# A change to a kernel

A Trainium2 kernel in raw Bass. Each change is traced through the code before it is run; then its result is given, and at the end why.

## The inputs

From the reference program:

~~~python
D_MODEL = 1024
BATCH = 1
SEQ = 256
DEPTH = 1
D_MIX = 512
N_BRANCH = 3
GLA_HEADS = 4
GLA_DK = 64
GLA_DV = 128
GLA_RANK = 16
GLA_TAU = 16.0
GLA_CHUNK = 64
POOL_WINDOWS = (2, 4, 8, 16)
POOL_GROUPS = 4
POOL_GC = D_MIX // POOL_GROUPS
MOBA_HEADS = 8
MOBA_DH = D_MIX // MOBA_HEADS
MOBA_BLOCK = 256
MOBA_TOPK = 3
MOBA_QBLOCK = 128
D_FF = -(-8 * D_MODEL // (3 * 256)) * 256
EPS = 1e-6
NEG = -1e30
IN_SIZES = (GLA_HEADS * GLA_DK, GLA_HEADS * GLA_DK, GLA_HEADS * GLA_DV, GLA_RANK,
            GLA_HEADS * GLA_DV, D_MIX, D_MIX, D_MIX, D_MIX, N_BRANCH * D_MODEL)
D_IN = sum(IN_SIZES)
D_FF_2 = 2816
HEAD_DIM = 64
NSA_HEADS = 8
NSA_KV_GROUPS = 2
NSA_HPG = NSA_HEADS // NSA_KV_GROUPS
CMP_BLOCK = 32
CMP_STRIDE = 16
CMP_HIDDEN = 256
SEL_BLOCK = 64
SEL_TOP_N = 16
SEL_Q_BLOCK = 64
WINDOW = 512
WIN_Q_BLOCK = 128
FOX_HEADS = 8
FOX_Q_BLOCK = 128
MEM_LEN = 256
MEM_HEADS = 4
MEM_HEAD_DIM = D_MODEL // MEM_HEADS
NUM_BUCKETS = 32
MAX_DISTANCE = 128
RMS_EPS = 1e-6
def setup_inputs(seed=0):
    out = dict(first_inputs(seed))
    for name, value in second_inputs(seed + 1).items():
        if name != "x":
            out[name + "_2"] = value
    return out
def setup_inputs(seed=0):
    import zlib
    import numpy as np
    out = dict(_drawn_inputs(seed))
    spreads = {}
    factors = {'gla_b_g': 2.933,
     'ffn1_norm_2': 8.0,
     'mix_norm_2': 8.0,
     'cmp_pos_k_2': 8.0,
     'cmp_pos_v_2': 3.42,
     'mem_q_norm_2': 8.0,
     'mem_kv_norm_2': 8.0,
     'ffn2_norm_2': 23.991,
     'final_norm_2': 8.378}
    for name, (base, spread) in spreads.items():
        noise = np.random.default_rng([zlib.crc32(name.encode()), seed]).standard_normal(out[name].shape)
        drawn = base * np.exp(spread * noise) if base else spread * noise
        out[name] = __import__('jax').numpy.asarray(drawn.astype(out[name].dtype))
    for name, factor in factors.items():
        out[name] = (out[name] * factor).astype(out[name].dtype)
    return out
~~~

## The kernel

This version passes the check below. Parts that the changes do not touch are left out, as marked.

~~~python
import itertools
from contextlib import ExitStack
import numpy as np
import concourse.bass as bass
from concourse import mybir
F32 = mybir.dt.float32
F32R = mybir.dt.float32r
U8 = mybir.dt.uint8
ALU = mybir.AluOpType
ACT = mybir.ActivationFunctionType
AX = mybir.AxisListType.X
NEG = -1e30
EPS = 1e-6
T = 256
D = 1024
FF = 2816
UNIT = 1024
NRAW = 4
# ... lines 19 to 21 left out
AHEAD = 2
# ... lines 23 to 72 left out
def unit_plan():
    units, chunks, at, held = [], {}, 0, []
    for name, weight, cols, rows in weight_chunks():
        n = len(cols) * (2 if isinstance(weight, tuple) else 1)
        kt = min(rows // 128, max(1, UNIT // n))
# ... lines 78 to 90 left out
C_ID, C_CM, C_INV, C_ROW, C_RST = 0, 128, 512, 576, 577
C_ALL = 577 + 256
def constants():
# ... lines 94 to 107 left out
    parts = []
# ... lines 109 to 113 left out
    alibi = np.concatenate(parts, 1)
    hot = np.zeros((33, 512), f)
# ... lines 116 to 126 left out
N_COLS = sum(w for _, w in COLS.values())
# ... lines 128 to 130 left out
        self.sem, self.n, self.value = sem, 0, {}
    def did(self, *key):
        self.n += 1
        if Signal.counting:
            self.value[key] = self.n
        assert self.value[key] == self.n, (self.sem.name, key)
        return self.sem, 1
    def at(self, *key):
        return self.sem, self.value.get(key, 0) if Signal.counting else self.value[key]
class Landing:
    def __init__(self, sem, times=1):
        self.sem, self.times = sem, times
    def at(self):
        return self.sem, 16 * self.times
# ... lines 145 to 147 left out
    def wait_ge(self, sem, value):
        if self.seen.get(sem.name, 0) < value:
            self.seen[sem.name] = value
            self.e.wait_ge(sem, value)
# ... lines 152 to 157 left out
class Banks:
# ... lines 159 to 163 left out
    def take(self, ring, *key):
        first, n = (0, 4) if ring == "big" else (4, 4)
# ... lines 166 to 170 left out
    def tile(self, *key):
        return self.tiles[self.where.get(key, (4, 1))[0]]
    def first(self, *key):
# ... lines 174 to 182 left out
    def out(self, *key):
        b, n = self.where.get(key, (4, 0))
        return self.sem_out[b], n
    def emptied(self, *key):
        return self.sem_out[self.where.get(key, (4, 0))[0]], 1
class Split:
    def __init__(self, hi, lo, first, ready, second=None, both=None):
        self.hi, self.lo, self.first, self.ready, self.second, self.both = hi, lo, first, ready, second, both
    def of(self, f, n):
        hi, lo, first = self.second if self.second and f >= 4 else (self.hi, self.lo, self.first)
        return hi[:, first + f:first + f + n, :], lo[:, first + f:first + f + n, :]
    def h(self, k):
        return self.of(k, 1)[0][:, 0, :]
    def l(self, k):
# ... lines 197 to 203 stand in the diff
            **{f"cq{h}": ("b", "n5") for h in range(4)}}
for _n in range(6):
    PRODUCTS[f"gt{_n}"] = ("a", "n0")
for _n in range(4):
    PRODUCTS[f"gg{_n}"] = ("a", "n3")
for _n in range(2):
    for _name, _of in (("br0", "gla"), ("br1", "pool"), ("br2", "yc"), ("wo", "mixed"), ("up1", "ofox"), ("up0", "onsa"),
                       ("mo", "y"), ("co", "co"), ("f0dn", "f0"), ("f1dn", "f1"), ("f2dn", "f2")):
        PRODUCTS[f"{_name}{_n}"] = ("a", _of)
for _n in range(NCH):
    for _name, _of in (("f0", "n1"), ("f1", "n2"), ("f2", "n6")):
# ... lines 215 to 221 stand in the diff
    STEPS[f"first{_i}"], STEPS[f"second{_i}"] = 2, 3 if _i == 5 else 4
for _i in range(3):
    for _n in range(NCH):
        STEPS[f"turn{_i}_{_n}"] = 5
THEN = {"fox": ("sel", 0), "sel": ("win", 2)}
def order(chunks, n_units):
# ... lines 228 to 232 left out
    def tick():
        for name in list(left):
            yield "step", name, 0, 0
            left[name] -= 1
            n, ahead = THEN.get(name, (None, 0))
# ... lines 238 to 247 left out
    def do(name):
        yield "do", name, 0, 0
    def product(name, mid={}, end_first=False, ahead=0, open_end=False, lead=AHEAD):
        for j, u in enumerate(chunks[name]):
            yield from split_to(u + lead)
            if j in mid:
                yield from mid[j]()
            yield "unit", name, j, u
            if end_first and u == chunks[name][-1]:
                yield "end", name, 0, 0
            yield from tick()
            if u == chunks[name][-1]:
                yield from split_to(u + ahead)
        if not end_first and not open_end:
            yield "end", name, 0, 0
    def at_once(name):
        def mid():
            spawn(name)
            yield from tick()
        return mid
    def ffn(i, first=0):
# ... lines 269 to 275 stand in the diff
            yield from split_to(u + AHEAD)
# ... lines 277 to 286 stand in the diff
    yield from do("begin")
    yield from do("first_unit")
    split[0] = 1
    yield from do("load_x0")
# ... lines 291 to 293 left out
    mid = {1: "quarter0_2", 3: "squares0_0", 4: "squares0_1"}
# ... lines 295 to 312 left out
        yield from product(name, ahead=AHEAD + 1 if name in ("gr", "mv") else 0, lead=AHEAD + 1 if name == "pu" else AHEAD)
# ... lines 314 to 364 left out
    yield from drain("fox")
# ... lines 366 to 369 left out
    yield from product("up00")
    spawn("y_first")
# ... lines 372 to 382 stand in the diff
    yield from do("row3")
    yield from woven(("f2gu0", "f2gu1"), {1: at_once("second6")}, {"f2gu0": "turn2_0", "f2gu1": "turn2_1"})
    yield from ffn(2, 2)
    yield from product("f2dn0", {10: drain})
# ... lines 387 to 390 left out
def build(nc, io):
    with ExitStack() as ctx:
        def sem(name):
            return ctx.enter_context(nc.semaphore(name))
# ... lines 395 to 408 left out
        hT = fix.new("hT", [128, 2, 8, T], F32R)
        hT_hi, hT_lo = hT[:, 0], hT[:, 1]
        raw = [fix.new(f"raw{i}", [128, UNIT]) for i in range(NRAW)]
        fix.off += (hT.manual_sbuf_range[0] - fix.off) % 512
        whi, wlo = ({}, {}), ({}, {})
# ... lines 414 to 418 left out
        cst = fix.new("cst", [128, C_ALL])
        cols = fix.new("cols", [128, N_COLS])
        row = fix.new("row", [128, D])
# ... lines 422 to 431 left out
        ident = cst[:, C_ID:C_ID + 128]
# ... lines 433 to 438 left out
        gv, gr = m1.new("gv", [128, 2, 512]), m1.new("gr", [128, 2, 512])
        mq, mk = m1.new("mq", [128, 4, T]), m1.new("mk", [128, 4, T])
        mv = m1.new("mv", [128, 2, 512])
        pu = m1.new("pu", [128, 4, 16 + T])
        gqk_off = m1.off
        gqk = m1.new("gqk", [128, 4, T])
# ... lines 445 to 449 left out
        msk = m1.new("msk", [128, 8, 128], U8)
        wg2 = m1.new("wg2", [128, 256], off=acc_off + 5120)
        wpl = m1.new("wpl", [128, 4, 128])
        g1T = m1.new("g1T", [128, 256], off=acc_off + 4096)
        gnw = m1.new("gnw", [128, 128])
# ... lines 455 to 458 left out
        memT = m1.new("memT", [128, 8, T], off=r2 + 16384)
# ... lines 460 to 468 left out
        alibi = m1.new("alibi", [128, 8 * 384], off=r2 + 16384)
# ... lines 470 to 526 left out
        hot = m2.new("hot", [128, 512], off=onsa.manual_sbuf_range[0])
# ... lines 528 to 572 left out
        psum = ctx.enter_context(nc.psum_tensor("ps", [128, 8, 512], F32))
        banks = [psum[:, i, :] for i in range(8)]
        ps = Banks(banks, [sem(f"bank{i}_full") for i in range(8)], [sem(f"bank{i}_out") for i in range(8)])
        s_raw = [sem(f"weights_landed{i}") for i in range(NRAW)]
        s_out = sem("output_stored")
        signals = []
        def signal(name):
            signals.append(Signal(sem(name)))
            return signals[-1]
        w_hi, w_lo, used = signal("weights_upper"), signal("weights_lower"), signal("unit_multiplied")
        x_hi, x_lo, x_new = signal("features_upper"), signal("features_lower"), signal("x_updated")
        squared, sums, root_v, root = signal("squares"), signal("sums_of_squares"), signal("root_var"), signal("root")
        polish, diag_v, wide_r = signal("root_polish"), signal("root_diagonal"), signal("root_across")
        ones_set, expo_set, warm = signal("ones_set"), signal("exponent_set"), signal("first_table")
        gated = signal("gates_mixed")
# ... lines 588 to 593 stand in the diff
        peak, expd, recip = signal("row_peaks"), signal("row_exponentials"), signal("row_reciprocals")
        normed = signal("rows_normalised")
        fox_g = signal("fox_biases")
        fox_a, fox_v, nsa_v, nsa_a = (signal(n) for n in ("fox_activations", "fox_decay", "nsa_small", "nsa_gelu"))
        tbl_v, kv_v, mem_v, mem_a = (signal(n) for n in ("table_row", "kv_scaled", "mem_small", "mem_exponentials"))
# ... lines 599 to 608 stand in the diff
        units, chunks, _ = unit_plan()
        plan = list(order(chunks, len(units)))
        ends = {name: chunks[name][-1] for name in chunks}
        loaded = {u: PRODUCTS[name][0] != "a" for name in chunks for u in chunks[name]}
        def slot(ws, u):
            return ws[loaded[u]][u % NSPL]
        class Norm:
# ... lines 616 to 619 left out
            def wide(self, p=128, n=2):
                return split_tokens(self.rT[0:p, :].unsqueeze(1).to_broadcast([p, n, T]))
        def on_bank(tag):
            return lambda k: ps.out("x", tag, k // 2)
# ... lines 624 to 630 stand in the diff
        parts["pool"] = Split(br_hi, br_lo, 4, on_bank("pool"))
        parts["yc"] = Split(yc_hi, yc_lo, 0, lambda k: ps.out("moba", "values", 1))
        parts["mixed"] = Split(hT_hi, hT_lo, 4, on_bank("mixed"), (br_hi, br_lo, 0))
# ... lines 634 to 639 left out
        norms = [Norm(i, f"n{i}", memx if i == 4 else x) for i in range(7)]
# ... lines 641 to 647 left out
            return {0: 2, 4: 4, 5: 2}.get(i, 3)
        def before_root(i):
            return {4: 2}.get(i, 0)
# ... lines 651 to 656 stand in the diff
                yield from ()
            return task
        def later(work, n=1):
            def task():
                for _ in range(n):
                    yield
                work()
            return task
        def score_pairs(name, qb):
            lower, upper = ((0, 2, 4, 6), (1, 3, 5, 7)) if name in ("moba", "fox") else ((0, 1, 2, 3), (4, 5, 6, 7))
# ... lines 667 to 705 left out
        def tensor(q):
# ... lines 707 to 710 left out
            def unit(name, j, u):
                kind, of = PRODUCTS[name]
                xs, ids = parts[of], chunks[name]
# ... lines 714 to 725 stand in the diff
                if u == 0:
                    for k in range(kt):
                        q.wait_ge(*x_hi.at("n0", "feature", k))
                        q.wait_ge(*w_hi.at(u, k))
# ... lines 730 to 732 left out
                        q.wait_ge(*xs.ready(k))
# ... lines 734 to 736 left out
                        q.wait_ge(*w_lo.at(u, k))
# ... lines 738 to 740 left out
                    r.then_inc(*used.did(u))
                    return
                if u == 1:
                    q.wait_ge(*xs.ready(kt - 1))
                    for k in range(kt):
                        q.wait_ge(*w_hi.at(u, k))
# ... lines 747 to 799 left out
                elif kind == "d":
                    for f in range(n // 128):
                        o, c = out[f], slice(128 * f, 128 * f + 128)
                        for k in range(kt):
                            e.matmul(o[:, :], hi[:, k, c], xs.hl(k0 + k), start=first and k == 0, stop=False,
# ... lines 805 to 810 stand in the diff
                        e.matmul(o, hi[:, k, :], in_turn(xs.h(k)), start=k == 0, stop=False)
                        e.matmul(o, lo[:, k, :], in_turn(xs.h(k)), start=False, stop=False)
                        r = e.matmul(o, hi[:, k, :], in_turn(xs.l(k)), start=False, stop=k == kt - 1)
                if name != "f2dn1" or j < len(ids) - 2:
                    r.then_inc(*used.did(u))
            def last_units(j, last, u, kt, n, k0, out, xs):
# ... lines 817 to 828 left out
                if j == last:
# ... lines 830 to 832 left out
                    rest = ps.take("big", "last_columns")
                    q.wait_ge(*ps.empty("last_columns"))
                    of(u - 1, k0 - kt, 1, 256, n, rest[:, 0:256], True).then_inc(*used.did(u - 1))
# ... lines 836 to 852 left out
            def across(i):
# ... lines 854 to 856 left out
                q.wait_ge(*ps.empty("across", i))
                for t in range(2):
                    r = e.matmul(s[:, 128 * t:128 * t + 128], ones[:, :], diag[:, t, :], start=True, stop=True)
                r.then_inc(*ps.filled("across", i))
            def rest(i):
                for _ in range(gaps(i)):
                    yield
                if i != 5:
                    across(i)
            def gla():
# ... lines 867 to 875 stand in the diff
                    yield
                for pr in range(2):
# ... lines 878 to 948 left out
            def together(name, score, value, ready, values_ready):
# ... lines 950 to 958 left out
                def values(qb):
# ... lines 960 to 964 left out
                    for f in range(4):
                        for k in range(qb + 1):
                            for half_ in range(2):
                                h = 2 * f + half_
                                r = e.matmul(s[64 * half_:64 * half_ + 64, 128 * f:128 * f + 128], value(h, k),
                                             PTs[qb][:, h * (qb + 1) + k, :], start=f == 0 and k == 0, stop=k == qb,
# ... lines 971 to 979 stand in the diff
                if name == "moba":
                    yield
# ... lines 982 to 1005 left out
            def fox():
# ... lines 1007 to 1124 left out
            def gf_tokens():
# ... lines 1126 to 1165 left out
            def first(i):
# ... lines 1167 to 1176 left out
            def y_half(n):
                turned("y", 4 * n, 4, lambda t: y2[:, t, 512 * n:512 * n + 512], lambda t: gated.at("y", 0, n, t))
            def new(i, n):
                half(i, n)
            run(q, unit=unit,
                do={"begin": begin,
                    **{f"new{i}_{n}": lambda i=i, n=n: new(i, n) for i in (1, 2) for n in range(2)}},
                tasks={"gla": gla, "pool": pool, "moba": moba, "fox": fox, "cmp": cmp, "sel": lambda: selected(0, "sel"),
                       "win": lambda: selected(1, "win"), "rel": rel_bias,
# ... lines 1186 to 1192 stand in the diff
        def scalar(q):
            e = q.e
            def split(u):
                if u >= NSPL:
# ... lines 1197 to 1203 stand in the diff
                    if tag in given:
                        p2 = given[tag][0][:, f:f + 2, :]
                        q.wait_ge(*given[tag][1][f // 2].at())
                    else:
                        p2 = ps.tile("x", tag, f // 2)[:, :].rearrange("p (i t) -> p i t", i=2)
                        q.wait_ge(*ps.full("x", tag, f // 2))
                        if tag == "co":
                            p2, hi = in_order(ps.tile("x", tag, f // 2)[:, :]), split_tokens(hi)
                    if scale is None:
                        e.activation(hi, p2, ACT.Copy).then_inc(*x_hi.did(tag, f // 2))
                    else:
                        if tag != "n0":
                            q.wait_ge(*land["cols"].at())
                        e.activation(hi[:, 0, :], p2[:, 0, :], ACT.Identity, scale=weight_of(tag, scale, f))
                        e.activation(hi[:, 1, :], p2[:, 1, :], ACT.Identity,
                                     scale=weight_of(tag, scale, f + 1)).then_inc(*x_hi.did(tag, f // 2))
            def first_unit():
                hi, _ = parts["n0"].of(0, 2)
                q.wait_ge(*land["xT0"].at())
                for k in range(2):
                    e.activation(hi[:, k, :], xT[:, k, :], ACT.Identity, scale=xT_at[:, k:k + 1]).then_inc(*x_hi.did("n0", "feature", k))
# ... lines 1225 to 1227 left out
                    else:
                        q.wait_ge(*land["raw0"].at())
                    e.activation(slot(whi, 0)[:, w], raw[0][:, w], ACT.Copy).then_inc(*w_hi.did(0, c))
            def half(i, n):
                upper(norms[i].dst, 4 * n, 4, norms[i].name)
            def square(out, in_, accum, *key, scale=1.0):
                if squared.n:
                    q.wait_ge(squared.sem, squared.n)
# ... lines 1236 to 1240 left out
            def rows_out(name, out):
                m = norm_of(name)
                for t in range(2):
                    o = out[:, t, :]
                    q.wait_ge(*used.at(ends[name]))
# ... lines 1246 to 1251 stand in the diff
                    q.wait_ge(*used.at(ends[name]))
                    q.wait_ge(*root.at(m.i))
                    e.activation(out[:, t, :], ps.tile(name, t)[:, :], ACT.Sigmoid,
                                 scale=m.r[:, t:t + 1]).then_inc(*ps.emptied(name, t))
# ... lines 1256 to 1258 left out
            def out_gr():
                for t in range(2):
                    q.wait_ge(*used.at(ends["gr"]))
                    q.wait_ge(*root.at(0))
                    e.activation(gr[:, t, :], ps.tile("gr", t)[:, :], ACT.Silu,
                                 scale=norms[0].r[:, t:t + 1]).then_inc(*ps.emptied("gr", t))
            def out_rms(i, name, n):
                ss = small("all", 4, "rms", i, "ss")
                for t in range(2):
                    q.wait_ge(*used.at(ends[name]))
# ... lines 1269 to 1423 left out
            def gf_tokens():
                yield
                q.wait_ge(*ps.full("gf_tokens"))
                e.activation(gf[:, :, :], ps.tile("gf_tokens")[:, 0:64].rearrange("p (t c) -> p t c", t=2),
                             ACT.Sigmoid).then_inc(*ps.emptied("gf_tokens"))
            def back(i):
# ... lines 1430 to 1437 left out
                s, mx, total = ps.tile("mem", "scores", h), small("m2", 2, "mem", "peak", h), small("m2", 2, "mem", "sums", h)
# ... lines 1439 to 1447 left out
                e.activation(PT_hi[:, h, :, :], ps.tile("mem", "turned", h)[:, :].rearrange("p (i t) -> p i t", i=4),
                             ACT.Copy).then_inc(*mem_a.did("upper", h))
                yield
                upper("co", 2 * h, 2)
            def first(i):
# ... lines 1453 to 1484 left out
            def standard_deviation(t):
                q.wait_ge(*squared.at("end", 1, 2 * t))
                q.wait_ge(*end_v.at("mean", t))
                e.activation(small("end", 1, "deviation", t), es[:, 2 + 2 * t:3 + 2 * t], ACT.Sqrt, scale=1.0 / D,
                             bias=small("end", 1, "mean", t)).then_inc(*end_a.did("deviation", t))
            def end_first():
# ... lines 1491 to 1495 left out
            def end():
# ... lines 1497 to 1501 left out
                for t in range(2):
                    q.wait_ge(*end_v.at("root", t))
                    q.wait_ge(*end_v.at("first", t))
                    q.wait_ge(*used.at(chunks["f2dn1"][-3]))
                    e.activation(xe[:, t, 0:512], xrow[:, t, :], ACT.Identity,
# ... lines 1507 to 1513 stand in the diff
            for n in range(4):
                ended[f"gg{n}"] = lambda n=n: sigmoids(f"gg{n}", gg[:, :, 512 * n:512 * n + 512])
# ... lines 1516 to 1525 left out
            run(q, split=split, end=ended,
                do={"begin": begin, "first_unit": first_unit,
                    **{f"quarter0_{n}": lambda n=n: upper("n0", 2 * n, 2, norms[0].name) for n in range(1, 4)},
                    **{f"squares0_{n}": lambda n=n: squares0(n) for n in range(2)}, **{f"back{i}": lambda i=i: back(i) for i in range(4)},
                    **{f"new{i}_{n}": lambda i=i, n=n: new(i, n) for i in (1, 2) for n in range(2)},
                    "end": end},
# ... lines 1532 to 1538 stand in the diff
            e = q.e
# ... lines 1540 to 1547 stand in the diff
                          else ps.tile("x", tag, f // 2)[:, :].rearrange("p (i t) -> p i t", i=2))
                    hi, lo = parts[tag].of(f, 2)
                    if tag == "co":
                        p2, hi, lo = in_order(ps.tile("x", tag, f // 2)[:, :]), split_tokens(hi), split_tokens(lo)
                    q.wait_ge(*x_hi.at(tag, f // 2))
                    if scale is None:
                        r = e.tensor_tensor(lo, p2, hi.bitcast(F32), ALU.subtract)
                    else:
                        for i in range(2):
                            r = e.scalar_tensor_tensor(
                                out=lo[:, i, :], in0=p2[:, i, :], scalar=weight_of(tag, scale, f + i),
                                in1=hi[:, i, :].bitcast(F32), op0=ALU.mult, op1=ALU.subtract)
                    r.then_inc(*(x_lo.did(tag, f // 2) if tag in given else ps.emptied("x", tag, f // 2)))
            def first_unit():
                hi, lo = parts["n0"].of(0, 2)
                for k in range(2):
                    q.wait_ge(*x_hi.at("n0", "feature", k))
                    e.scalar_tensor_tensor(out=lo[:, k, :], in0=xT[:, k, :], scalar=xT_at[:, k:k + 1], in1=hi[:, k, :].bitcast(F32),
                                           op0=ALU.mult, op1=ALU.subtract).then_inc(*(x_lo.did("n0", 0) if k else x_lo.did("n0", "first")))
                    c, w = pieces(0)[k]
                    q.wait_ge(*w_hi.at(0, c))
                    e.tensor_tensor(slot(wlo, 0)[:, w], raw[0][:, w], slot(whi, 0)[:, w].bitcast(F32),
                                    ALU.subtract).then_inc(*w_lo.did(0, c))
# ... lines 1571 to 1595 left out
            def across(i):
                q.wait_ge(*ps.full("across", i))
                e.tensor_copy(norms[i].rT[:, :], ps.tile("across", i)[:, 0:T]).then_inc(*ps.emptied("across", i))
            def rest(i):
                root_sum(i)
                for _ in range(before_root(i)):
                    yield
                rstd(norms[i].r, 2, "all", i)
                if i == 5:
                    q.wait_ge(*root.at(5))
                    e.tensor_scalar(small("m2", 2, "mem", "scale"), norms[5].r, 1.0 / 16, None, ALU.mult).then_inc(*mem_v.did("scale"))
                    return
                diagonal(i)
                for _ in range(gaps(i) - before_root(i)):
                    yield
                across(i)
            def kept(name, out, scale=1.0, n=2):
                m = norm_of(name)
                for i in range(n):
                    p2, o = in_order(ps.tile(name, i)[:, :]), split_tokens(out[:, 2 * i:2 * i + 2, :])
                    q.wait_ge(*used.at(ends[name]))
                    q.wait_ge(*ps.out("across", m.i))
                    if scale == 1.0 or name == "qk" and i == 0:
                        r = e.tensor_tensor(o, p2, m.wide(), ALU.mult)
                    else:
                        for f in range(2):
# ... lines 1622 to 1627 stand in the diff
                q.wait_ge(*ps.out("across", m.i))
                e.tensor_tensor(split_tokens(out[0:n, :].unsqueeze(1)), in_order(ps.tile(name, 0)[0:n, 0:T]), m.wide(n, 1),
                                ALU.mult).then_inc(*ps.emptied(name, 0))
            def out_gr():
                for t in range(2):
                    g4 = gr[:, t, :].rearrange("p (h d) -> p h d", h=4)
                    q.wait_ge(*ps.out("gr", t))
                    q.wait_ge(*land["gnw"].at())
                    e.tensor_tensor(g4, g4, gnw[:, :].unsqueeze(1).to_broadcast([128, 4, 128]),
                                    ALU.mult).then_inc(*gr_v.did(t))
                e.memset(pu[:, :, 0:16], 0.0).then_inc(*pu_z.did())
            def out_pu():
                for i in range(2):
                    p2 = in_order(ps.tile("pu", i)[:, :])
                    q.wait_ge(*used.at(ends["pu"]))
                    q.wait_ge(*ps.out("across", 0))
                    e.tensor_tensor(split_tokens(pu[:, 2 * i:2 * i + 2, 16:272]), p2, norms[0].wide(),
                                    ALU.mult).then_inc(*ps.emptied("pu", i))
            def out_mixed(name, i, n, key, gate, out, tmp, last):
                for t in range(2):
                    gsl = gate[:, t, 1024 * i + 512 * n:1024 * i + 512 * n + 512]
                    o = out[:, t, 512 * n:512 * n + 512]
                    q.wait_ge(*used.at(ends[name]))
# ... lines 1651 to 2049 left out
            def back(i):
                hi, lo, whole, _ = backs[i]
                q.wait_ge(*mem_a.at("back", i))
                e.tensor_tensor(lo, whole, hi.bitcast(F32), ALU.subtract).then_inc(*mem_v.did("back", i))
# ... lines 2054 to 2060 left out
                e.tensor_reduce(mx, ps.tile("mem", "scores", h)[:, :].rearrange("p (i t) -> p i t", i=2), AX,
                                ALU.max).then_inc(*mem_v.did("max", h))
# ... lines 2063 to 2070 left out
                e.tensor_tensor(cP[:, :, h, :], cP[:, :, h, :], spread(rec, 256), ALU.mult).then_inc(*normed.did("mem", h))
                yield
                q.wait_ge(*mem_a.at("upper", h))
                e.tensor_tensor(PT_lo[:, h, :, :], ps.tile("mem", "turned", h)[:, :].rearrange("p (i t) -> p i t", i=4),
                                PT_hi[:, h, :, :].bitcast(F32), ALU.subtract).then_inc(*ps.emptied("mem", "turned", h))
                yield
                lower("co", 2 * h, 2)
            def first(i):
# ... lines 2079 to 2084 left out
            def end_first():
# ... lines 2086 to 2089 left out
                    e.tensor_tensor(xrow[:, t, :], x[:, t, 0:512], row[:, 0:512], ALU.mult).then_inc(*end_v.did("first", t))
            def end():
# ... lines 2092 to 2156 left out
                q.wait_ge(*end_v.at("root", 1))
                for i in (1, 2):
                    q.wait_ge(*end_v.at("added", i))
# ... lines 2160 to 2166 stand in the diff
            for n in range(2):
                for i in range(3):
                    ended[f"br{i}{n}"] = lambda i=i, n=n: out_mixed(
# ... lines 2170 to 2185 left out
            run(q, split=split, end=ended,
                do={"begin": begin, "first_unit": first_unit,
                    **{f"quarter0_{n}": lambda n=n: lower("n0", 2 * n, 2, norms[0].name) for n in range(1, 4)},
                    "sum0": lambda: sum_of(0), "sum1": lambda: sum_of(1), **{f"back{i}": lambda i=i: back(i) for i in range(4)},
                    **{f"new{i}_{n}": lambda i=i, n=n: half(i, n) for i in (1, 2) for n in range(2)},
# ... lines 2191 to 2197 stand in the diff
        def gpsimd(q):
            e = q.e
            def power(y, total, n, mean, stage, *key):
# ... lines 2201 to 2205 left out
            def rest(i):
                q.wait_ge(*sums.at(i))
                power(norms[i].r, norms[i].s2, 2, 1.0 / D, "all", i)
                for _ in range(gaps(i)):
                    yield
# ... lines 2211 to 2272 left out
        def sync(q):
            e = q.e
            def load(name, out, in_):
                e.dma_start(out, in_).then_inc(land[name].sem, 16)
# ... lines 2277 to 2294 left out
            def row2():
# ... lines 2296 to 2383 left out
            def end():
# ... lines 2385 to 2392 left out
            for i in range(4):
# ... lines 2394 to 2400 left out
                for c, sem in enumerate((land["raw0"].sem, s_raw[0])):
                    src = bass.AP(tensor=io["wflat"].tensor, offset=off + n * c, ap=[[2 * n, 128], [1, n]])
                    e.dma_start(raw[0][:, n * c:n * c + n], src).then_inc(sem, 16)
# ... lines 2404 to 2406 left out
                split(0)
            def load_x(t):
# ... lines 2409 to 2415 stand in the diff
                tasks={"memory": memory, "moba": moba, "rel": rel_bias, "decay": decay, "cmp": across_halves, "w1": load_w1})
        Signal.counting = True
# ... lines 2418 to 2440 left out
def lay_out(inputs):
    arrays = {n: np.ascontiguousarray(inputs[n]) for n in _RAW}
    units, chunks, total = unit_plan()
    flat = np.empty(total, np.float32)
    for name, weight, cols, rows in weight_chunks():
# ... lines 2446 to 2454 left out
    cols = np.zeros((128, N_COLS), np.float32)
# ... lines 2456 to 2468 left out
def kernel(**inputs):
# ... lines 2470 to 2473 left out
    io = {n[3:]: nc.dram_tensor(n, a.shape, mybir.dt.from_np(a.dtype), kind="ExternalInput").ap()
          for n, a in arrays.items()}
    io["out"] = nc.dram_tensor("out", (1, T, D), F32, kind="ExternalOutput").ap()
# ... lines 2477 to 2479 left out
~~~

## The check

Each version is built for the chip and then run in the instruction-level simulator with its race detector on. The run must end, and the outputs must be finite and agree with the reference within bounds. A version can fail by a data race, a semaphore race, a deadlock, NaN or inf, wrong values, a read of memory that it has not written, or a refusal by the build. The simulator fills memory that was never written with NaN and refuses most reads of bytes that still belong to an earlier tile.

## Change 1, to the kernel above

~~~diff
--- before.py
+++ after.py
@@ -197,7 +197,7 @@
         return self.of(k, 1)[1][:, 0, :]
     def hl(self, k):
         return self.both[:, :, k, :].rearrange("p s (a b) -> p s b a", a=2)
-PRODUCTS = {"qk": ("b", "n0"), "g1": ("s", "n0"), "gv": ("a", "n0"), "gr": ("a", "n0"), "pu": ("b", "n0"),
+PRODUCTS = {"qk": ("b", "n0"), "g1": ("k", "n0"), "gv": ("a", "n0"), "gr": ("a", "n0"), "pu": ("b", "n0"),
             "mq": ("b", "n0"), "mk": ("b", "n0"), "mv": ("a", "n0"), "qf": ("b", "n3"), "kf": ("b", "n3"),
             "vf": ("a", "n3"), "gf": ("s", "n3"), "kv": ("b", "n3"), "qn": ("b", "n3"), "ksw": ("b", "n3"),
             "vsw": ("a", "n3"), "mkv0": ("b", "n4"), "mkv1": ("b", "n4"), "mkv2": ("a", "n4"), "mkv3": ("a", "n4"),
@@ -215,7 +215,7 @@
         PRODUCTS[f"{_name}gu{_n}"] = ("d", _of)
 NORMS = ("norm_mix_pre", "norm_ffn_pre", "ffn1_norm_2", "mix_norm_2", "mem_kv_norm_2", "mem_q_norm_2", "ffn2_norm_2")
 STEPS = {"gla": 26, "pool": 5, "moba": 14, "fox": 10, "decay": 5, "cmp": 11, "sel": 10, "win": 10, "mixed_first": 3, "mixed_second": 2, "rel": 17, "memory": 20, "w1": 15,
-         "gf_tokens": 2, "y_first": 1, "y_second": 1, **{f"mem{h}": 4 for h in range(4)}, "end_first": 2}
+         "gf_tokens": 2, "y_first": 1, "y_second": 2, **{f"mem{h}": 4 for h in range(4)}, "end_first": 2}
 for _i in range(7):
     STEPS[f"rest{_i}"] = 4
 for _i in (3, 5, 6):
@@ -269,7 +269,7 @@
         for c in range(first, NCH):
             yield from product(f"f{i}gu{c}")
             spawn(f"turn{i}_{c}")
-    def woven(halves, mid={}, then={}, ahead=0):
+    def woven(halves, mid={}, then={}, ahead=0, end_first=()):
         n = len(chunks[halves[0]]) // 2
         for i, (name, j) in enumerate((name, j) for first in (0, n) for name in halves for j in range(first, first + n)):
             u = chunks[name][j]
@@ -277,10 +277,12 @@
             if i in mid:
                 yield from mid[i]()
             yield "unit", name, j, u
+            if j == 2 * n - 1 and name in end_first:
+                yield "end", name, 0, 0
             yield from tick()
             if u == chunks[halves[1]][-1]:
                 yield from split_to(u + ahead)
-            if j == 2 * n - 1:
+            if j == 2 * n - 1 and name not in end_first:
                 yield "end", name, 0, 0
                 if name in then:
                     spawn(then[name])
@@ -372,11 +374,11 @@
     yield from product("up01")
     yield from drain()
     spawn("y_second")
-    yield from woven(("mo0", "mo1"), {i + 2: lambda i=i: do(f"back{i}") for i in range(4)}, then={"mo0": "first5"})
+    yield from woven(("mo0", "mo1"), {i + 4: lambda i=i: do(f"back{i}") for i in range(2)}, then={"mo0": "first5"})
     yield from drain()
-    yield from woven(("cq0", "cq1"), {1: at_once("second5")}, {"cq0": "mem0", "cq1": "mem1"})
+    yield from woven(("cq0", "cq1"), {1: at_once("second5")}, {"cq0": "mem0", "cq1": "mem1"}, end_first=("cq1",))
     for h in (2, 3):
-        yield from product(f"cq{h}", end_first=True)
+        yield from product(f"cq{h}", {} if h == 3 else {i: lambda i=i: do(f"back{i + 2}") for i in range(2)}, end_first=h == 3)
         spawn(f"mem{h}")
     yield from woven(("co0", "co1"), then={"co0": "first6"})
     yield from drain()
@@ -588,6 +590,7 @@
         silu, hid_v, hid_h, hid_l = (signal(n) for n in ("ffn_silu", "ffn_product", "ffn_upper", "ffn_lower"))
         hid_s, hid_g, half_root = signal("ffn_second_parts"), signal("ffn_gate_scaled"), signal("root_halved")
         rms_v = signal("rms_product")
+        g1_s, g1_v = signal("g1_second_half"), signal("g1_scaled")
         gla_a, gla_v = signal("gla_activations"), signal("gla_elementwise")
         pool_g, pool_v = signal("pool_windows"), signal("pool_difference")
         gr_a, gr_v, pu_z = signal("gate_silu"), signal("gate_scaled"), signal("pool_margin")
@@ -599,10 +602,11 @@
         end_v, end_a = signal("end_products"), signal("end_scaled")
         part_done = signal("last_product_parts")
         land = {n: Landing(sem("l_" + n)) for n in (
-            "raw0", "xT0", "xT1", "xT2", "xT3", "memT", "x0", "x1", "ident", "cst", "cols", "msk", "wg2", "wpl", "gnw", "row", "alibi", "row2", "pos0", "pos1", "hot",
+            "raw0", "xT0", "xT1", "xT2", "xT3", "memT", "x0", "x1", "ident", "cst", "cols", "msk", "wpl", "gnw", "row", "alibi", "row2", "pos0", "pos1", "hot",
             "tbl", "w2k0", "w2k1", "w2v", "mem", "decays", "dec0", "dec1", "scr", "row3", "ck_out",
             "cv_out", "ck", "cv")}
         land["kvx"] = Landing(sem("l_kvx"), 2)
+        land["wg2"] = Landing(sem("l_wg2"), 2)
         land["wide"] = Landing(sem("l_wide"), 4)
         land.update({f"rel{i}": Landing(sem(f"l_rel{i}"), 2) for i in range(2)})
         land.update({f"w1{i}": Landing(sem(f"l_w1{i}"), 4) for i in range(2)})
@@ -624,7 +628,7 @@
         def on_lower(tag):
             return lambda k: x_lo.at(tag, k // 2)
         parts = {f"n{i}": Split(hT_hi, hT_lo, 0, on_bank(f"n{i}"), both=hT) for i in range(7)}
-        parts["n0"] = Split(hT_hi, hT_lo, 0, lambda k: x_lo.at("n0", k // 2) if k else x_lo.at("n0", "first"))
+        parts["n0"] = Split(hT_hi, hT_lo, 0, lambda k: x_lo.at("n0", k // 2) if k else x_lo.at("n0", "first"), both=hT)
         parts["n4"] = Split(n4_hi, n4_lo, 0, on_lower("n4"))
         given = {"n0": (xT, [land[f"xT{i}"] for i in range(4)]), "n4": (memT, [land["memT"]] * 4)}
         parts["gla"] = Split(br_hi, br_lo, 0, on_bank("gla"))
@@ -651,6 +655,15 @@
         def pieces(u):
             _, k, n, _ = units[u]
             return [(c, slice(n * c, n * c + n)) for c in range(k)] if u < NFIRST else [(0, slice(0, k * n))]
+        def both_parts(u):
+            _, k, n, _ = units[u]
+            return slot(whi, u)[:, 0:2 * k * n].rearrange("p (k n) -> p k n", n=2 * n)
+        def part_of(u, i):
+            n = units[u][2]
+            return both_parts(u)[:, :, n * i:n * i + n]
+        def raw_of(u):
+            _, k, n, _ = units[u]
+            return raw[u % NRAW][:, 0:k * n].rearrange("p (k n) -> p k n", n=n)
         def once(work):
             def task():
                 work()
@@ -714,12 +727,12 @@
                 _, kt, n, k0 = units[u]
                 hi = slot(whi, u)[:, 0:kt * n].rearrange("p (k n) -> p k n", n=n)
                 lo = slot(wlo, u)[:, 0:kt * n].rearrange("p (k n) -> p k n", n=n)
-                n_out = {"a": 2, "b": n // 256, "d": n // 128, "s": 1}[kind]
+                n_out = {"a": 2, "b": n // 256, "d": n // 128, "s": 1, "k": 1}[kind]
                 if j == 0:
                     for i in range(n_out):
                         ps.take("big", name, i)
                         q.wait_ge(*ps.empty(name, i))
-                    if kind == "s":
+                    if kind in "sk":
                         ps.turn["big"] += 1
                 out = [ps.tile(name, i) for i in range(n_out)]
                 first, last = j == 0, j == len(ids) - 1
@@ -805,6 +818,9 @@
                                      skip_group_check=True)
                             r = e.matmul(o[:, 0:256], lo[:, k, c], in_turn(xs.h(k0 + k)), start=False,
                                          stop=last and k == kt - 1, skip_group_check=True)
+                elif kind == "k":
+                    for k in range(kt):
+                        r = e.matmul(out[0][0:2 * n, :], both_parts(u)[:, k, :], xs.hl(k), start=k == 0, stop=k == kt - 1)
                 else:
                     o = out[0][0:n, 0:T]
                     for k in range(kt):
@@ -867,9 +883,9 @@
                 s = ps.take("small", "gla_logits")
                 q.wait_ge(*ps.empty("gla_logits"))
                 q.wait_ge(*land["wg2"].at())
-                q.wait_ge(*ps.out("g1", 0))
+                q.wait_ge(*g1_v.at())
                 for f in range(2):
-                    r = e.matmul(s[:, 256 * f:256 * f + 256], wg2[0:16, 128 * f:128 * f + 128], g1T[0:16, :],
+                    r = e.matmul(s[:, 256 * f:256 * f + 256], wg2[0:32, 128 * f:128 * f + 128], g1T[0:32, :],
                                  start=True, stop=True)
                 r.then_inc(*ps.filled("gla_logits"))
                 for _ in range(6):
@@ -971,9 +987,12 @@
                                              skip_group_check=True, tile_position=(0, 64 * half_))
                     r.then_inc(*ps.filled(name, "values", qb))
                 scores(0, 0)
-                yield
+                if name != "fox":
+                    yield
                 scores(1, 0)
                 yield
+                if name == "fox":
+                    yield
                 scores(1, 1)
                 yield
                 yield
@@ -1186,7 +1205,7 @@
                        "memory": memory, "gf_tokens": gf_tokens, **{f"mem{h}": lambda h=h: mem_head(h) for h in range(4)},
                        "mixed_first": later(lambda: mixed_half(0), 2),
                        "mixed_second": later(lambda: mixed_half(1)),
-                       "y_first": once(lambda: y_half(0)), "y_second": once(lambda: y_half(1)),
+                       "y_first": once(lambda: y_half(0)), "y_second": later(lambda: y_half(1)),
                        "rest0": lambda: rest(0), "rest1": lambda: rest(1), "rest2": lambda: rest(2),
                        "first3": once(lambda: first(3)), "first5": once(lambda: first(5)), "first6": once(lambda: first(6)),
                        "second3": lambda: second(3), "second5": lambda: second(5), "second6": lambda: second(6)})
@@ -1197,7 +1216,10 @@
                     q.wait_ge(*used.at(u - NSPL))
                 for c, w in pieces(u):
                     q.wait_ge(s_raw[u % NRAW], 16 * (u // NRAW + 1))
-                    e.activation(slot(whi, u)[:, w], raw[u % NRAW][:, w], ACT.Copy).then_inc(*w_hi.did(u, c))
+                    if u == ends["g1"]:
+                        e.activation(part_of(u, 0), raw_of(u), ACT.Copy).then_inc(*w_hi.did(u, c))
+                    else:
+                        e.activation(slot(whi, u)[:, w], raw[u % NRAW][:, w], ACT.Copy).then_inc(*w_hi.did(u, c))
             def upper(tag, f0, n, scale=None):
                 for f in range(f0, f0 + n, 2):
                     hi, _ = parts[tag].of(f, 2)
@@ -1246,6 +1268,10 @@
                     q.wait_ge(*root.at(m.i))
                     e.activation(o, ps.tile(name, t)[:, 0:o.shape[-1]], ACT.Identity,
                                  scale=m.r[:, t:t + 1]).then_inc(*ps.emptied(name, t))
+            def out_g1():
+                q.wait_ge(*used.at(ends["g1"]))
+                e.activation(g1T[0:32, :].rearrange("p (a j) -> p a j", a=2),
+                             ps.tile("g1", 0)[0:32, 256:512].rearrange("p (j a) -> p a j", a=2), ACT.Copy).then_inc(*g1_s.did())
             def sigmoids(name, out):
                 m = norm_of(name)
                 for t in range(2):
@@ -1507,7 +1533,7 @@
                                  scale=small("end", 1, "r", t)).then_inc(*end_a.did(t))
                 q.wait_ge(*end_a.at(1))
                 e.dma_start(io["out"].rearrange("a (k p) d -> p (a k) d", p=128)[:, 1, 0:512], xe[:, 1, 0:512]).then_inc(s_out, 16)
-            ended = {"gv": lambda: rows_out("gv", gv), "gr": out_gr, "mv": lambda: rows_out("mv", mv),
+            ended = {"gv": lambda: rows_out("gv", gv), "g1": out_g1, "gr": out_gr, "mv": lambda: rows_out("mv", mv),
                      "vf": lambda: rows_out("vf", vf), "vsw": out_vsw}
             for n in range(6):
                 ended[f"gt{n}"] = lambda n=n: sigmoids(f"gt{n}", gates[:, :, 512 * n:512 * n + 512])
@@ -1532,7 +1558,7 @@
                 tasks={"gla": gla, "pool": pool, "moba": moba, "fox": lambda: together("fox"), "decay": once(decay), "cmp": cmp, "sel": lambda: together("sel"), "win": lambda: together("win"), "memory": memory,
                        "gf_tokens": gf_tokens, **{f"mem{h}": lambda h=h: mem_head(h) for h in range(4)},
                        "mixed_first": later(lambda: upper("mixed", 0, 4), 2), "mixed_second": later(lambda: upper("mixed", 4, 4)),
-                       "y_first": once(lambda: upper("y", 0, 4)), "y_second": once(lambda: upper("y", 4, 4)), "end_first": end_first,
+                       "y_first": once(lambda: upper("y", 0, 4)), "y_second": later(lambda: upper("y", 4, 4)), "end_first": end_first,
                        "first3": lambda: first(3), "first5": lambda: first(5), "first6": lambda: first(6),
                        "second3": lambda: second(3), "second5": lambda: second(5), "second6": lambda: second(6), **turns})
         def vector(q):
@@ -1540,8 +1566,11 @@
             def split(u):
                 for c, w in pieces(u):
                     q.wait_ge(*w_hi.at(u, c))
-                    e.tensor_tensor(slot(wlo, u)[:, w], raw[u % NRAW][:, w], slot(whi, u)[:, w].bitcast(F32),
-                                    ALU.subtract).then_inc(*w_lo.did(u, c))
+                    if u == ends["g1"]:
+                        e.tensor_tensor(part_of(u, 1), raw_of(u), part_of(u, 0).bitcast(F32), ALU.subtract).then_inc(*w_lo.did(u, c))
+                    else:
+                        e.tensor_tensor(slot(wlo, u)[:, w], raw[u % NRAW][:, w], slot(whi, u)[:, w].bitcast(F32),
+                                        ALU.subtract).then_inc(*w_lo.did(u, c))
             def lower(tag, f0, n, scale=None):
                 for f in range(f0, f0 + n, 2):
                     p2 = (given[tag][0][:, f:f + 2, :] if tag in given
@@ -1622,6 +1651,14 @@
                             r = e.scalar_tensor_tensor(out=o[:, f], in0=p2[:, f], scalar=scale, in1=m.wide()[:, f],
                                                        op0=ALU.mult, op1=ALU.mult)
                     r.then_inc(*ps.emptied(name, i))
+            def sum_g1():
+                g = g1T[0:32, :].rearrange("p (a j) -> p a j", a=2)
+                q.wait_ge(*used.at(ends["g1"]))
+                q.wait_ge(*g1_s.at())
+                e.tensor_tensor(g, ps.tile("g1", 0)[0:32, 0:256].rearrange("p (j a) -> p a j", a=2), g, ALU.add).then_inc(*ps.emptied("g1", 0))
+                q.wait_ge(*ps.out("g1", 0))
+                q.wait_ge(*ps.out("across", 0))
+                e.tensor_tensor(g1T[0:32, :], g1T[0:32, :], norms[0].rT[0:32, :], ALU.mult).then_inc(*g1_v.did())
             def few(name, n, out):
                 m = norm_of(name)
                 q.wait_ge(*used.at(ends[name]))
@@ -2160,7 +2197,7 @@
                 q.wait_ge(*used.at(chunks["f2dn1"][-3]))
                 e.scalar_tensor_tensor(out=xe[:, 1, 512:1024], in0=x[:, 1, 512:1024], scalar=of_token("r", 1), in1=row[:, 512:1024],
                                        op0=ALU.mult, op1=ALU.mult).then_inc(*end_v.did("second", 1))
-            ended = {"qk": lambda: kept("qk", gqk, 0.125), "g1": lambda: few("g1", 16, g1T), "gr": out_gr, "pu": out_pu,
+            ended = {"qk": lambda: kept("qk", gqk, 0.125), "g1": sum_g1, "gr": out_gr, "pu": out_pu,
                      "mq": lambda: kept("mq", mq, 0.125), "mk": lambda: kept("mk", mk), "qf": lambda: kept("qf", qf, 0.125),
                      "kf": lambda: kept("kf", kf), "gf": lambda: few("gf", 32, gfT), "kv": out_kv,
                      "qn": lambda: kept("qn", qn, 0.125), "ksw": out_ksw}
@@ -2191,7 +2228,7 @@
                     "end": end},
                 tasks={"gla": gla, "pool": pool, "moba": moba, "fox": fox, "decay": once(decay), "cmp": cmp, "sel": lambda: selected(0, "sel"), "win": lambda: selected(1, "win"), "rel": rel_bias, "memory": memory,
                        **{f"mem{h}": lambda h=h: mem_head(h) for h in range(4)}, "mixed_first": later(lambda: lower("mixed", 0, 4), 2), "mixed_second": later(lambda: lower("mixed", 4, 4)),
-                       "y_first": once(lambda: lower("y", 0, 4)), "y_second": once(lambda: lower("y", 4, 4)), "end_first": end_first, "rest0": lambda: rest(0), "rest1": lambda: rest(1),
+                       "y_first": once(lambda: lower("y", 0, 4)), "y_second": later(lambda: lower("y", 4, 4)), "end_first": end_first, "rest0": lambda: rest(0), "rest1": lambda: rest(1),
                        "rest2": lambda: rest(2), "first3": once(lambda: first(3)), "first5": once(lambda: first(5)),
                        "first6": once(lambda: first(6)), "second3": lambda: second(3), "second5": lambda: second(5),
                        "second6": lambda: second(6), **turns})
@@ -2409,7 +2446,8 @@
                 load(f"x{t}", x[:, t, :], xin[:, t, :])
             def load_x1():
                 load_x(1)
-                load("wg2", wg2[0:16, :], io["gla_w_g2"].rearrange("a r c -> (a r) c"))
+                for i in range(2):
+                    load("wg2", wg2[16 * i:16 * i + 16, :], io["gla_w_g2"].rearrange("a r c -> (a r) c"))
                 load("ident", cst[:, 0:128], io["c_cst"][:, 0:128])
             run(q, split=split, do={"first_unit": first_unit, "load_x0": lambda: load_x(0), "load_x1": load_x1, "late_constants": late_constants, "row2": row2, "mixer2": mixer2, "row3": row3, "put_by": put_by, "recall": recall,
                             "end": end},
~~~

### Trace

1. The hunks in order.
   - `PRODUCTS`: `g1` moves from kind "s" to "k".
   - `STEPS`: `y_second` goes from 1 to 2.
   - `woven`: gains `end_first`. A named product yields "end" before the tick, and the old closing block gains `name not in end_first`.
   - Plan: `back0` and `back1` move to mid 4 and 5 of `mo0`/`mo1`. `back2` and `back3` move to `cq2` j = 0 and 1. `cq0`/`cq1` get `end_first=("cq1",)`, and `cq2` loses end_first.
   - New signals `g1_s` and `g1_v`. `land["wg2"]` now counts two DMAs.
   - `parts["n0"]` gets `both=hT`. Helpers `both_parts`, `part_of` and `raw_of` are new.
   - Tensor `unit`: kind "k" with one bank and 2n = 32 rows by 512 columns.
   - `gla`: waits on `g1_v` and contracts over 32 partitions.
   - `together`: a yield moves for `fox`.
   - `y_second` uses `later` on tensor, scalar and vector.
   - Scalar and vector `split`: a special case for `g1`. New `out_g1` and `sum_g1`. Two `wg2` loads.

2. `g1` sizes. With n = 16 and 1024 rows, `kt = min(8, 1024 // 16)` = 8, so there is one unit. `raw_of` is [128, 8, 16], which is 128 columns. `both_parts` is [128, 8, 32], which is 256 of the slot's columns. `part_of(u, 0)` takes columns 0:16 of each group and `part_of(u, 1)` takes 16:32. The two writes are disjoint and together cover every column that the matmul reads.
   - Could vector overwrite a slot still being multiplied? Scalar first does `q.wait_ge(*used.at(u - NSPL))`, and vector waits on `w_hi.at(u, c)` from after that. The order carries over, so this closes.

3. The product. `both_parts(u)[:, k, :]` is [128, 32] and `xs.hl(k)` is [128, 2, 128, 2], which makes 512 moving columns. The output is 32 rows × 512 fp32 = 2 KiB per partition, exactly one bank. The Trainium skill's PSUM page allows 512 fp32 columns per matmul. `start=k == 0` covers the whole output and k = 7 stops it. Rows 0:16 hold upper weights and 16:32 lower weights. Columns 0:256 hold upper features and 256:512 lower ones. All four products are present. Without `both=hT`, `hl` would fail on None; the diff supplies it.

4. The evacuation. Scalar waits for `used.at(ends["g1"])`, copies columns 256:512 into `g1T[0:32]` and raises `g1_s`. Vector does `q.wait_ge(*g1_s.at())`, adds columns 0:256 and raises `emptied("g1", 0)`. The two bank readers are ordered by `g1_s`, so no bank collision arises. Vector then waits for its own add with `ps.out("g1", 0)` before the in-place multiply. That covers the same-engine read after write that the Trainium skill's VectorE page warns of. The view `p (j a) -> p a j` undoes the interleaving made by `hl`'s `p s (a b) -> p s b a`, and `norms[0].rT` stays in storage order.

5. `gla` reads `wg2[0:32]`. Two DMAs write partitions 0:16 and 16:32, and each adds 16 to one semaphore. The only printed wait is `land["wg2"].at()`, whose value is 16·2 = 32. The DMA page says an intermediate value on a shared semaphore tells nothing, but only the full total is awaited. Both halves of g1T meet the same weights, so contracting 32 rows sums the hi and lo parts. This is correct.

6. `y_second`. `later` with n = 1 yields once and then works, which fits STEPS 2. It is spawned before `woven(("mo0", "mo1"))`. With 512 columns kt is 2, so there are 4 units per half and n = 2. The order is mo0 j0, j1, mo1 j0, j1, mo0 j2 and so on. The ticks after i = 0 and i = 1 run the two steps, while features 4 to 7 are first needed at i = 4. All three engines change alike, so this closes. In `fox`, only a yield moves from after `scores(0, 0)` to after `scores(1, 0)`; the count is unchanged.

7. `back2` and `back3`. `cq2` is 256 wide if four heads of 256 are meant, so kt = 4 and it has units j = 0 and 1; both mids fire. Tensor's use of those values is in lines left out, so whether it could wait too early is not settled here.

8. `woven(("cq0", "cq1"), ..., {"cq0": "mem0", "cq1": "mem1"}, end_first=("cq1",))` by hand. Each has 2 units and n = 1. The order is i = 0 cq0 j0, i = 1 cq1 j0, i = 2 cq0 j1, i = 3 cq1 j1.
   - i = 2: j == 1 and `cq0` is not in end_first. After the tick come "end" and `spawn("mem0")`.
   - i = 3: `if j == 2 * n - 1 and name in end_first:` yields "end" for `cq1`, then the tick runs. The closing test `if j == 2 * n - 1 and name not in end_first:` is false.

9. Is `mem1` spawned anyway? The lines `if name in then:` and `spawn(then[name])` are indented under that false condition. The early-end branch holds only the yield. The hunk runs up to the plan's `yield from do("begin")`, so nothing else belongs to `woven`. The following loop is `for h in (2, 3):` with `spawn(f"mem{h}")`, and then comes `woven(("co0", "co1"), ...)`. Nothing spawns `mem1`, so no engine steps it.

10. What is lost. Head 1's scores, exponentials and turned rows are missing. So are scalar's `upper("co", 2 * h, 2)` and vector's `lower("co", 2 * h, 2)` for h = 1, which write features 2 and 3 of `parts["co"]`. Heads 0, 2 and 3 write features 0–1, 4–5 and 6–7. `PRODUCTS` gives `co0` and `co1` the operand "co", and they contract over all eight features.

11. Does the consumer hang or fail in the build? The line defining `parts["co"]` is left out, but `lower` signals it through `ps.emptied("x", tag, f // 2)`, which fits readiness through `ps.out`. For a key never taken, `b, n = self.where.get(key, (4, 0))` gives the value 0. `wait_ge` emits a wait only for `self.seen.get(sem.name, 0) < value`, so none is issued: no deadlock and no KeyError from this wait. The matmul then reads the two features with no producer.

12. Which bytes are those? `co` likely does not lie over the live n5 in `hT`, because head 0 writes it while `cq3` still reads n5. A tile of its own would hold unwritten bytes or those of an earlier tile at that offset. A buffer reused under one name would give stale finite values instead. The allocation is left out, so this part remains a likelihood.

13. Ranking. The missing `mem1` is certain on every schedule. Its first sign is most likely `co0` reading features 2 and 3 that were never written under that tile. Wrong values is the next candidate, if the storage is a reused tile. The g1 rewrite holds up in the printed lines. The forecast is a failure by reading unwritten or foreign bytes.

Verdict before the run: it reads memory that it has not written, or goes out of bounds (chance of passing: 3 in 100).

### Result

The version read memory that it had not written, or went out of bounds.

~~~text
RuntimeError: Attempt to read data for sbuf tensor cm_oT_hi_183 (id: 141) accessed memory that's potentially conflicting with
  - m2_Pb_142 (line 408, 
~~~

## Trying a fix

Steps 9 to 11 found it. Tensor `cm_oT_hi_183` (id 141) is likely the `co` operand whose features 2 and 3 lack a writer; `m2_Pb_142`, with line 408, is the conflicting tile before the message is cut. The repair must spawn `mem1` after `cq1`'s tick.

~~~diff
--- before.py
+++ after.py
@@ -283,6 +283,7 @@
             if u == chunks[halves[1]][-1]:
                 yield from split_to(u + ahead)
-            if j == 2 * n - 1 and name not in end_first:
-                yield "end", name, 0, 0
+            if j == 2 * n - 1:
+                if name not in end_first:
+                    yield "end", name, 0, 0
                 if name in then:
                     spawn(then[name])
~~~

`cq1` still ends before its tick, and `mem1` is spawned after it, as before the change, so its `upper` and `lower` write features 2 and 3 before `co0`. No other call names `end_first`, so other products keep their order and no name ends twice. The remaining risk is `back2` and `back3`: they now run inside `cq2`, after `mem0` has begun, and the memory heads' waits on them are left out. A pass is the likelier outcome. Chance of passing: 86 in 100.

The patched version passed the check.

The run confirms that the missing spawn was the fault and that the moved `back2` and `back3` raise none in the simulator; the patched version was not run on a chip. The patch cures it and gives up nothing. The forecast's "No other call names `end_first`" is false: `product(f"cq{h}", ...)` passes `end_first=h == 3`; only no other `woven` call does. The cause's "must" is too strong: the run tested only that place.

## Why change 1 failed

The rule that refuses the read is the checker's: it refuses most reads of bytes that still belong to an earlier tile. That the refused read is a `co0` or `co1` matmul is likely, since the allocation is left out. By the code, a chip would replace head 1's contribution by whatever bytes lay there (not run). Before the change, the closing test had no `end_first` term, so the spawn was reached.

The trace in hindsight. The forecast before the run was right. Steps 8 and 9 decided it by running `cq0`/`cq1` to i = 3 and reading the indentation of the spawn; step 10 named the missing features 2 and 3. Step 12 rested on an unseen allocation and left open whether the bytes would be refused or be stale finite values; the run refused them. The inference in step 11 that `parts["co"]` uses `ps.out` readiness rested on a left-out definition; the run is consistent with no hang there. Step 7 left the waits for `back2` and `back3` open; the patched version passes the check, so the simulator finds no fault in them.

To carry over. When a branch is split so that an event can be emitted early, check that everything else in the old branch, such as a spawn of follow-up work, is still reached on both paths, by running the last trip for each name.
